# A change to a kernel

A Trainium2 kernel in Tile. Each change is traced through the code before it is run; then its result is given, and at the end why.

## The inputs

From the reference program:

~~~python
D_MODEL = 1024
BATCH = 1
SEQ = 512
DEPTH = 1
GRID_W = 64
CTX_LEN = 256
RMS_EPS = 1e-6
SSD_HEAD_DIM = 64
SSD_WIDTH = D_MODEL
SSD_HEADS = SSD_WIDTH // SSD_HEAD_DIM
SSD_GROUPS = 2
SSD_STATE = 128
SSD_CONV = 3
SSD_CHUNK = 128
SSD_XBC = SSD_WIDTH + 2 * SSD_GROUPS * SSD_STATE
POOL_WINDOWS = (2, 4, 8, 16)
POOL_WIDTH = D_MODEL // 2
POOL_GROUP_DIM = POOL_WIDTH // len(POOL_WINDOWS)
NA_HEAD_DIM = 64
NA_WIDTH = D_MODEL // 2
NA_HEADS = NA_WIDTH // NA_HEAD_DIM
NA_KH = 8
NA_KW = 16
MIX_WIDTH = SSD_WIDTH + POOL_WIDTH + NA_WIDTH
IN_WIDTH = SSD_WIDTH + SSD_XBC + 2 * SSD_HEADS + POOL_WIDTH + 3 * NA_WIDTH
PEER_HEADS = 8
PEER_NKEYS = 128
PEER_EXPERTS = PEER_NKEYS * PEER_NKEYS
PEER_QDIM = 256
PEER_TOPK = 16
PEER_BLOCK = 128
kernel_name = 'hybrid_ssd_pool_natten_peer_dit'
_drawn_inputs = setup_inputs
def setup_inputs(seed: int = 0) -> dict:
    key = jax.random.key(seed)
    ks = jax.random.split(key, 24)
    L, D = DEPTH, D_MODEL
    nrm = lambda k, shape, s: jax.random.normal(k, shape, jnp.float32) * s
    dt0 = jnp.exp(jax.random.uniform(ks[9], (L, 2, SSD_HEADS), jnp.float32, math.log(1e-3), math.log(1e-1)))
    dt_bias = dt0 + jnp.log(-jnp.expm1(-dt0))
    return {
        'x': nrm(ks[0], (BATCH, SEQ, D), 1.0),
        'c': nrm(ks[1], (BATCH, D), 1.0),
        'ctx': nrm(ks[2], (BATCH, CTX_LEN, D), 1.0),
        'c_ctx': nrm(ks[3], (D,), 0.5),
        'ada_w': nrm(ks[4], (L, D, 6 * D), 0.5 * D ** -0.5),
        'ada_b': nrm(ks[5], (L, 6 * D), 0.01),
        'norm1_g': 1.0 + nrm(ks[6], (L, D), 0.01),
        'w_in': nrm(ks[7], (L, D, IN_WIDTH), D ** -0.5),
        'conv_w': nrm(ks[8], (L, SSD_CONV, SSD_XBC), SSD_CONV ** -0.5),
        'conv_b': nrm(ks[10], (L, SSD_XBC), 0.01),
        'a_log': jnp.log(jax.random.uniform(ks[11], (L, 2, SSD_HEADS), jnp.float32, 1.0, 16.0)),
        'dt_bias': dt_bias,
        'd_skip': 1.0 + nrm(ks[12], (L, SSD_HEADS), 0.1),
        'ssd_norm_g': 1.0 + nrm(ks[13], (L, SSD_WIDTH), 0.01),
        'pool_w': nrm(ks[14], (L, len(POOL_WINDOWS), POOL_GROUP_DIM, POOL_GROUP_DIM), POOL_GROUP_DIM ** -0.5),
        'pool_scale': 1.0 + nrm(ks[15], (L, POOL_WIDTH), 0.1),
        'na_rpb': nrm(ks[16], (L, NA_HEADS, 2 * NA_KH - 1, 2 * NA_KW - 1), 0.02),
        'w_out': nrm(ks[17], (L, MIX_WIDTH, D), MIX_WIDTH ** -0.5),
        'norm2_g': 1.0 + nrm(ks[18], (L, D), 0.01),
        'peer_wq': nrm(ks[19], (L, D, PEER_HEADS * PEER_QDIM), D ** -0.5),
        'peer_keys': nrm(ks[20], (L, PEER_HEADS, 2, PEER_NKEYS, PEER_QDIM // 2), (PEER_QDIM // 2) ** -0.5),
        'peer_u': nrm(ks[21], (L, PEER_EXPERTS, D), D ** -0.5),
        'peer_v': nrm(ks[22], (L, PEER_EXPERTS, D), PEER_TOPK ** -0.5),
        'final_g': 1.0 + nrm(ks[23], (D,), 0.01),
    }
def setup_inputs(seed=0):
    import zlib
    import numpy as np
    out = dict(_drawn_inputs(seed))
    spreads = {}
    factors = {'ctx': 3.932,
     'c_ctx': 3.865,
     'ada_b': 5.026,
     'norm1_g': 8.0,
     'conv_b': 64.0,
     'd_skip': 47.216,
     'ssd_norm_g': 64.0,
     'pool_scale': 3.921,
     'na_rpb': 64.0,
     'norm2_g': 64.0,
     'final_g': 34.655}
    for name, (base, spread) in spreads.items():
        noise = np.random.default_rng([zlib.crc32(name.encode()), seed]).standard_normal(out[name].shape)
        drawn = base * np.exp(spread * noise) if base else spread * noise
        out[name] = __import__('jax').numpy.asarray(drawn.astype(out[name].dtype))
    for name, factor in factors.items():
        out[name] = (out[name] * factor).astype(out[name].dtype)
    return out
~~~

## The kernel

This version passes the check below. Parts that the changes do not touch are left out, as marked.

~~~python
import numpy as np
from contextlib import ExitStack
import concourse.bass as bass
import concourse.tile as tile
from concourse import mybir
F32 = mybir.dt.float32
F32R = mybir.dt.float32r
F16 = mybir.dt.float16
I32 = mybir.dt.int32
U32 = mybir.dt.uint32
AF = mybir.ActivationFunctionType
ALU = mybir.AluOpType
AX = mybir.AxisListType
PSUM = bass.MemoryType.PSUM
P = 128
D = 1024
KB = D // P
SEQ = 512
CTX = 256
NTOK = SEQ + CTX
NX = SEQ // P
NT = NTOK // P
NH = 16
# ... lines 24 to 35 left out
C_ID, C_U, C_L, C_SU, C_SL, C_ONE, C_SEL = 0, 128, 256, 384, 512, 640, 768
# ... lines 37 to 57 left out
def _poolcnt():
    t = np.arange(SEQ)
    out = np.zeros((4, SEQ), np.float32)
    for i, w in enumerate(WINDOWS):
# ... lines 62 to 64 left out
    return np.ascontiguousarray(np.broadcast_to(out.reshape(1, 4 * SEQ), (P, 4 * SEQ)))
def layout(i):
# ... lines 67 to 77 left out
    ab = np.zeros((P, 3, 512), np.float32)
    b = f["ada_b"][0].reshape(3, 4, 512)
    for j in range(4):
        ab[32 * j] = b[:, j]
        ab[32 * j + 1] = b[:, j]
    A["ada_b"] = ab[:, 1:].reshape(P, 2 * 512)
# ... lines 84 to 93 left out
    rows = np.concatenate([f["a_log"][0].reshape(32), f["dt_bias"][0].reshape(32), f["d_skip"][0]])
    A["rowv"] = np.broadcast_to(rows[None], (P, 80))
    A["rowg"] = np.broadcast_to(np.concatenate([f["norm2_g"][0], f["final_g"]])[None], (P, 2048))
# ... lines 97 to 106 left out
    for v, g in enumerate((0, 1, 3)):
        for ci in range(16):
            c = g * 16 + ci
            cs = min(max(c - 8, 0), 48)
            for kc in range(cs, cs + 16):
# ... lines 112 to 128 left out
def build(tc, A, out, dbg=None):
    nc = tc.nc
    V, S, G, PE = nc.vector, nc.scalar, nc.gpsimd, nc.tensor
# ... lines 132 to 135 left out
    class Pools:
        def __init__(self):
            self.st = ExitStack()
        def sb(self, name, bufs=1, side="left"):
            with tc.using_default_side(side):
                return self.st.enter_context(tc.tile_pool(name=name, bufs=bufs))
        def ps(self, name, bufs=1, side="left"):
            with tc.using_default_side(side):
                return self.st.enter_context(tc.tile_pool(name=name, bufs=bufs, space=PSUM))
        def close(self):
            self.st.close()
    def split(hi, lo, full, eng=None, lows=None):
        S.activation(hi, full, AF.Copy)
        def low():
            (eng or V).tensor_tensor(lo, full, hi.bitcast(F32), ALU.subtract)
        if lows is None:
# ... lines 152 to 154 left out
    def mm3(ps, ah, al, bh, bl, start, stop):
        PE.matmul(ps, ah, bh, start=start, stop=False)
        PE.matmul(ps, ah, bl, start=False, stop=False)
        PE.matmul(ps, al, bh, start=False, stop=stop)
    class Stream:
        def __init__(self):
            self.raw, self.spl, self.i, self.j = [], [], 0, 0
        def extend(self, pools, tag, nraw, nspl, side):
            if nraw:
                self.raw += [pools.sb("wraw" + tag, bufs=nraw, side=side)] * nraw
            if nspl:
                self.spl += [pools.sb("wspl" + tag, bufs=nspl, side=side)] * nspl
# ... lines 167 to 171 left out
            nc.sync.dma_start(raw if len(src.shape) == 2 else raw.rearrange("p (k c) -> p k c", k=src.shape[1]), src)
            return raw
        def split(self, raw, nk, eng=None, lows=None):
            ws = self.spl[self.j % len(self.spl)]
            self.j += 1
            h = ws.tile([P, 1024], F32R, name="wh")
            l = ws.tile([P, 1024], F32R, name="wl")
            split(h, l, raw, eng, lows)
            return h.rearrange("p (k c) -> p k c", k=nk), l.rearrange("p (k c) -> p k c", k=nk)
    def wstream(pools, tag, nraw, nspl, side):
        st = Stream()
        st.extend(pools, tag, nraw, nspl, side)
        return st.load, st.split
    def kpc(src):
        return src.rearrange("(k p) c -> p k c", p=P)
    root = Pools()
    pers = root.sb("pers")
    cc = pers.tile([P, KB, 32], F32, name="cc")
    nc.sync.dma_start(cc, A["cc"].rearrange("p (k c) -> p k c", k=KB))
    cst = pers.tile([P, NCST], F32, name="cst")
    nc.scalar.dma_start(cst[:, 0:P], A["cst"][:, 0:P])
    ident = cst[:, C_ID:C_ID + P]
    U_in, L_in = cst[:, C_U:C_U + P], cst[:, C_L:C_L + P]
    SU, SL, ONE = cst[:, C_SU:C_SU + P], cst[:, C_SL:C_SL + P], cst[:, C_ONE:C_ONE + P]
    colv = pers.tile([P, 92], F32, name="colv")
    rowv = pers.tile([P, 80], F32, name="rowv")
    n1g, n2g, sng = colv[:, 0:8], colv[:, 8:16], colv[:, 16:24]
    convw, convb, pscale = colv[:, 24:60], colv[:, 60:72], colv[:, 72:76]
    epsc = pers.tile([P, 1], F32, name="epsc")
    V.memset(epsc, EPS)
    mod = pers.tile([P, 2, 512], F32, name="mod")
    mod1T = pers.tile([P, KB, 2, 2], F32, name="mod1T")
    sc1T = pers.tile([P, KB, 2], F32, name="sc1T")
    sc2T = pers.tile([P, KB], F32, name="sc2T")
    sh2T = pers.tile([P, KB], F32, name="sh2T")
# ... lines 207 to 212 stand in the diff
    act_d = tc.dram_tile([len(AHEAD), P, TD], F32, name="act_d")
    def rstd_of(pool, ssq, n, width):
        std = pool.tile([P, n], F32, name="std")
        S.activation(std, ssq, AF.Sqrt, bias=epsc, scale=1.0 / width)
        r = pool.tile([P, n], F32, name="rstd")
        V.reciprocal(r, std)
        return r
    def rsqrt_of(pool, ssq, width):
        m = pool.tile([P, 1], F32, name="rqm")
        u = pool.tile([P, 1], F32, name="rqu")
        r = pool.tile([P, 1], F32, name="rqr")
        V.tensor_scalar(m, ssq, 1.0 / width, EPS, ALU.mult, ALU.add)
        V.tensor_scalar(u.bitcast(I32), m.bitcast(I32), 1, None, ALU.logical_shift_right)
        V.tensor_scalar(r.bitcast(I32), u.bitcast(I32), -1.0, float(0x5f3759df), ALU.mult, ALU.add)
        V.tensor_scalar(m, m, -0.5, None, ALU.mult)
        for _ in range(3):
            V.scalar_tensor_tensor(u, r, m, r, ALU.mult, ALU.mult)
            V.scalar_tensor_tensor(r, u, 1.5, r, ALU.add, ALU.mult)
        return r
    nap = Pools()
    na1 = nap.sb("na1")
    kT = na1.tile([P, 4, NTOK], F32, name="kT")
    qT = na1.tile([P, 4, SEQ], F32, name="qT")
    vc = na1.tile([P, 2, 512], F32, name="vc")
    ssdp = Pools()
    si = ssdp.sb("ssdin", side="right")
    xsn = si.tile([P, NT, D], F32, name="xsn")
    Bn = si.tile([P, NT, 256], F32, name="Bn")
    BT = si.tile([P, 2, 770], F32, name="BT")
    CT = si.tile([P, 2, SEQ], F32, name="CT")
    dtn = si.tile([P, 2, NT, NH], F32, name="dtn")
    an = si.tile([P, 2, NT, NH], F32, name="an")
    gp = Pools()
    up = gp.sb("uT")
# ... lines 247 to 249 left out
    ws.extend(gp, "G", 3, 2, "left")
    wload, wspl = ws.load, ws.split
    gps = Pools()
    psG = gps.ps("psG", bufs=6)
    psT = gps.ps("psT", bufs=2)
    ucp = Pools()
    upc = ucp.sb("uTc")
    uch = upc.tile([P, KB, CTX], F32R, name="uch")
    ucl = upc.tile([P, KB, CTX], F32R, name="ucl")
    ap_ = Pools()
    ws.extend(ap_, "A", 0, 1, "left")
    a1 = ap_.sb("a1")
# ... lines 262 to 268 left out
    for t in range(NT):
        src = A["x"][t * P:(t + 1) * P, :] if t < NX else A["ctx"][(t - NX) * P:(t - NX + 1) * P, :]
# ... lines 271 to 273 left out
    S.activation(a1.tile([P, 1], F32, name="warm"), epsc, AF.Sqrt)
# ... lines 275 to 279 left out
    def x_T(t):
        for q4 in range(2):
            pt = psT.tile([P, 4, P], F32, name="pt")
            for j in range(4):
                kb = q4 * 4 + j
                PE.transpose(pt[:, j, :], xin[t][:, kb * P:(kb + 1) * P], ident)
# ... lines 286 to 288 left out
            else:
                S.activation(dst, pt, AF.Copy)
    slots = [xsn[:, t, :] for t in range(NT)] + [ap.rearrange("p a b -> p (a b)")[:, 0:1024] for ap in (Bn, BT, CT)]
    a_todo = [(q, kp) for q in range(4) for kp in range(4)]
    a_raw, raws, spls = {}, {}, {}
    def a_load(n=1):
        for _ in range(n):
            if a_todo:
                q, kp = a_todo.pop(0)
# ... lines 298 to 303 left out
    def a_mm(q, kp):
        w = a_raw.pop((q, kp))
        for k2 in range(2):
            for i in range(2):
                j = 2 * k2 + i
                PE.matmul(aps[32 * j:32 * j + 32, q % 2 * 256:q % 2 * 256 + 256], cc[:, 2 * kp + k2, :], w[:, k2, i, :],
# ... lines 310 to 316 left out
    def a_mod(q):
# ... lines 318 to 320 left out
        for i in range(2):
            PE.transpose(pt[:, i, :], m[:, i * P:(i + 1) * P], ident)
# ... lines 323 to 325 left out
        bias = colv[:, 76:92].rearrange("p (k s) -> p k s", s=2)[:, ks].unsqueeze(3).broadcast_to([P, 2, 2, 2])
        V.tensor_tensor(mt, pv[:, 1], bias, ALU.add)
        V.tensor_tensor(mt, mt, pv[:, 0], ALU.add)
        V.scalar_tensor_tensor(sc1T[:, ks], mt[:, :, 1, :], 1.0, n1g[:, ks].unsqueeze(2).broadcast_to([P, 2, 2]), ALU.add, ALU.mult)
    ulow = {}
    def u_high(kb):
        uf = a1.tile([P, NTOK], F32, name="uf", bufs=2)
        for cond, cs in ((0, slice(0, SEQ)), (1, slice(SEQ, NTOK))):
            V.tensor_scalar(uf[:, cs], xT[:, kb, cs], sc1T[:, kb, cond:cond + 1], mod1T[:, kb, 0, cond:cond + 1], ALU.mult, ALU.add)
        ulow[kb] = []
        split(uh[:, kb, :], ul[:, kb, :], uf[:, :SEQ], G, ulow[kb])
        split(uch[:, kb, :], ucl[:, kb, :], uf[:, SEQ:], V, ulow[kb])
    def u_low(kb):
        for f in ulow.pop(kb):
            f()
    wlow = {}
    def w_split(cb):
        spls[cb] = wspl(raws.pop(cb), KB, None, wlow.setdefault(cb, []))
    def w_low(cb):
        wlow.pop(cb)[0]()
    def mm_xc(px, pc, h, l, k):
        s, e = k == 0, k == KB - 1
        PE.matmul(px, h[:, k, :], uh[:, k, :], start=s, stop=False)
        PE.matmul(pc, h[:, k, :], uch[:, k, :], start=s, stop=False)
        PE.matmul(px, h[:, k, :], ul[:, k, :], start=False, stop=False)
        PE.matmul(pc, h[:, k, :], ucl[:, k, :], start=False, stop=False)
        PE.matmul(px, l[:, k, :], uh[:, k, :], start=False, stop=e)
        PE.matmul(pc, l[:, k, :], uch[:, k, :], start=False, stop=e)
# ... lines 354 to 375 left out
    order.close()
    early = list(zip(pxs, pcs))
    for nm, ap in (("uh", uh), ("ul", ul), ("uch", uch), ("ucl", ucl)):
        dump(nm, ap.bitcast(F32))
    ws.keep(3, 2)
    ap_.close()
# ... lines 382 to 391 left out
    def projN(c0, nt):
        accs = [psG.tile([P, 512], F32, name="acc") for _ in range(nt)]
        for kk in range(4):
            h, l = wspl(wload(kpc(A["w_in"][kk * 256:(kk + 1) * 256, c0:c0 + 512])), 2)
            for t in range(nt):
                for k2 in range(2):
                    k = kk * 2 + k2
                    ah_, al_, tx = (uh, ul, t) if t < NX else (uch, ucl, t - NX)
# ... lines 400 to 402 left out
    adp = Pools()
    ad1 = adp.sb("ad1")
    def ada_bank(bank, pool):
        adab = pool.tile([P, 512], F32, name="adab")
        nc.scalar.dma_start(adab, A["ada_b"][:, (bank - 1) * 512:bank * 512])
        ps = psG.tile([P, 512], F32, name="acc")
        for k in range(KB):
            for jj in range(2):
                w = xin[(2 * k + jj) % NT]
                nc.sync.dma_start(w, A["ada_w"][k * P:(k + 1) * P, (bank - 1) * 2048 + jj * 1024:(bank - 1) * 2048 + (jj + 1) * 1024])
                for j2 in range(2):
                    j = jj * 2 + j2
                    PE.matmul(ps[32 * j:32 * j + 32, :], cc[:, k, :], w[:, j2 * 512:(j2 + 1) * 512],
# ... lines 416 to 420 left out
        for q in range(4):
            PE.transpose(pt[:, q, :], m[:, q * P:(q + 1) * P], ident)
        yield pt.rearrange("p m (j r) -> p j m r", r=32)
    def ada_rest():
        for r in ada_bank(1, ad1):
            if r is not None:
                V.tensor_copy(jm(sh2T), r[:, 2:4, :, 0])
            yield
        for r in ada_bank(2, ad1):
            if r is not None:
# ... lines 431 to 433 left out
    cvp = Pools()
    tp = cvp.sb("tmpC", bufs=2, side="right")
# ... lines 436 to 441 left out
    def dt_part():
        dtx = tp.tile([P, 2, NT, NH], F32, name="dtx", bufs=1)
# ... lines 444 to 448 left out
        def dir_bc(ap, n):
            return ap.rearrange("p (d h) -> p d h", d=2).unsqueeze(2).broadcast_to([P, 2, n, NH])
        pds = (psG.tile([P, 512], F32, name="acc")[0:64, :], psG.tile([P, 512], F32, name="acc")[0:64, 0:CTX])
        for k in range(KB):
            for hl in range(2):
                for pd, us in zip(pds, ((uh, ul), (uch, ucl))):
                    PE.matmul(pd, whl[:, k], us[hl][:, k, :], start=k + hl == 0, stop=k == KB - 1 and hl == 1)
        dts = tp.tile([64, NTOK], F32, name="dts", bufs=1)
        S.activation(dts[:, :SEQ], pds[0], AF.Copy)
        S.activation(dts[:, SEQ:], pds[1], AF.Copy)
        yield
        pt = psT.tile([P, 4, P], F32, name="pt").rearrange("p a b -> p (a b)")
        for t in range(NT):
            PE.transpose(pt[:, t * 64:(t + 1) * 64], dts[:, t * P:(t + 1) * P], ident[0:64, 0:64])
# ... lines 463 to 466 left out
        t1, t2, t3 = (tp.tile([P, 2 * NT * NH], F32, name=nm, bufs=1) for nm in ("sp1", "sp2", "sp3"))
        V.scalar_tensor_tensor(t1, sx, -1.0, sx, ALU.mult, ALU.max)
        S.activation(t1, t1, AF.Exp, scale=-1.0)
        V.tensor_scalar(t2, t1, 2.0, None, ALU.add)
        V.reciprocal(t2, t2)
        V.tensor_tensor(t1, t1, t2, ALU.mult)
        V.tensor_tensor(t2, t1, t1, ALU.mult)
        V.tensor_scalar(t3, t2, 2.0 / 17, None, ALU.mult)
        for n in (15, 13, 11, 9, 7, 5, 3):
            V.scalar_tensor_tensor(t3, t3, 2.0 / n, t2, ALU.add, ALU.mult)
        V.scalar_tensor_tensor(t3, t3, 2.0, t1, ALU.add, ALU.mult)
        V.scalar_tensor_tensor(dtn.rearrange("p d t h -> p (d t h)"), sx, 0.0, t3, ALU.max, ALU.add)
        ah = tp.tile([P, 32], F32, name="ah", bufs=1)
        S.activation(ah, rowv[:, 0:32], AF.Exp)
        V.tensor_scalar(ah, ah, -1.0, None, ALU.mult)
        V.tensor_tensor(an, dtn, dir_bc(ah, NT), ALU.mult)
        dump("dtn", dtn)
    dtp = dt_part()
    for cb in range(12):
# ... lines 486 to 490 left out
        S.activation(xp[:, 1:513], px, AF.Copy)
        S.activation(xp[:, 515:771], pc[:, :CTX], AF.Copy)
# ... lines 493 to 503 left out
        for j in range(4):
            PE.transpose(pt[:, j, :], sT[:, j * P:(j + 1) * P], ident)
        V.tensor_copy(dst[:, 0:4, :], pt)
        pt = psT.tile([P, 4, P], F32, name="pt")
        for j in range(2):
            PE.transpose(pt[:, j, :], sT[:, 514 + j * P:514 + (j + 1) * P], ident)
        S.activation(dst[:, 4:6, :], pt[:, 0:2, :], AF.Copy)
# ... lines 511 to 513 left out
    cvp.close()
    plp = Pools()
    pl1 = plp.sb("pl1", side="right")
    pl2 = plp.sb("pl2", bufs=3, side="right")
# ... lines 518 to 521 left out
    def pool_out(b, src, dst):
        pp = psG.tile([P, 512], F32, name="acc")
        PE.matmul(pp, pw[:, b, :], src[:, 8:520], start=True, stop=True)
        S.activation(dst[:, 8:520], pp, AF.Copy, scale=pscale[:, b:b + 1])
        nc.scalar.dma_start(mix_d[8 + b], dst[:, 8:520])
    for b in range(4):
        pcnt = pl2.tile([P, SEQ], F32, name="pcnt")
        nc.scalar.dma_start(pcnt, A["pcnt"][:, b * SEQ:(b + 1) * SEQ])
        px, _ = projT(A["w_in"][:, PL0 + b * P:PL0 + (b + 1) * P], False)
        next(ada, None)
        pl = pl2.tile([P, LP], F32, name="pl")
        G.memset(pl[:, 0:8], 0.0)
        G.memset(pl[:, 520:528], 0.0)
        S.activation(pl[:, 8:520], px, AF.Copy)
        a, bb = pl2.tile([P, LP], F32, name="pa"), pl2.tile([P, LP], F32, name="pb")
        G.tensor_tensor(a[:, 1:528], pl[:, 0:527], pl[:, 1:528], ALU.add)
        cur, nxt = a, bb
        for w in WINDOWS[1:b + 1]:
            d, lo = w // 4, w // 2
            G.tensor_tensor(nxt[:, lo:LP - lo], cur[:, lo - d:LP - lo - d], cur[:, lo + d:LP - lo + d], ALU.add)
            cur, nxt = nxt, cur
        G.tensor_tensor(nxt[:, 8:520], cur[:, 8:520], pcnt, ALU.mult)
        G.tensor_tensor(nxt[:, 8:520], nxt[:, 8:520], pl[:, 8:520], ALU.subtract)
        pend.append((b, nxt, cur))
        if len(pend) > 2:
            pool_out(*pend.pop(0))
    for b in range(4):
        px, pc = projT(A["w_in"][:, K0 + b * P:K0 + (b + 1) * P])
        S.activation(kT[:, b, :SEQ], px, AF.Copy)
        S.activation(kT[:, b, SEQ:], pc[:, :CTX], AF.Copy)
        next(ada, None)
        if pend:
            pool_out(*pend.pop(0))
    for t, acc in enumerate(projN(V0, NT)):
        if t < NX:
            vt = ad1.tile([P, 512], F32, name="vt", bufs=3)
            V.tensor_copy(vt, acc)
            nc.scalar.dma_start(v_d[t * P:(t + 1) * P, :], vt)
        else:
            V.tensor_copy(vc[:, t - NX, :], acc)
    plp.close()
# ... lines 563 to 570 stand in the diff
    m1 = mp.sb("m1", side="right")
    m2 = mp.sb("m2", bufs=2, side="right")
    psM = mp.ps("psM", bufs=2)
    psY = mp.ps("psY", bufs=1)
    gps = Pools()
    psG = gps.ps("psG2", bufs=4, side="right")
    order = ExitStack()
    order.enter_context(tc.manual_schedule())
    plan = {}
    def at(step, f, *a):
        plan.setdefault(step, []).append((f, a))
    def before(step, f, *a):
        plan.setdefault(step, []).insert(0, (f, a))
    def run(step):
        for f, a in plan.pop(step, ()):
            f(*a)
    pieces = [(kpc(A["w_in"][kk * 256:(kk + 1) * 256, half * 512:(half + 1) * 512]), 2) for half in range(2) for kk in range(4)]
    pieces += [(kpc(A["w_in"][:, Q0 + b * P:Q0 + (b + 1) * P]), KB) for b in range(4)]
    raws, spls, zacc = {}, {}, {}
    def p_load(i):
        if i < len(pieces):
            raws[i] = wload(pieces[i][0])
    def p_split(i):
# ... lines 594 to 600 stand in the diff
        h, l = spls[half * 4 + kk]
        if kk == 0:
            zacc[t] = psG.tile([P, 512], F32, name="acc")
        for k2 in range(2):
            k = kk * 2 + k2
            mm3(zacc[t], uh[:, k, t * P:(t + 1) * P], ul[:, k, t * P:(t + 1) * P], h[:, k2, :], l[:, k2, :],
                k == 0, k == KB - 1)
    def q_out(b):
        V.tensor_scalar(qT[:, b, :].rearrange("p (g r c) -> p r g c", g=4, c=16),
                        zacc.pop(b).rearrange("p (r g c) -> p r g c", g=4, c=16), HD ** -0.5, None, ALU.mult)
    def q_mm(b, part):
        h, l = spls[8 + b]
        if part == 0:
            zacc[b] = psG.tile([P, 512], F32, name="acc")
        for k in (2 * part, 2 * part + 1):
            mm3(zacc[b], h[:, k, :], l[:, k, :], uh[:, k, :], ul[:, k, :], k == 0, k == KB - 1)
    p_load(0)
    p_load(1)
    p_split(0)
    for g in range(4):
        at(2 + g, nc.sync.dma_start, vw_d[g], v_d.rearrange("(r c) d -> r c d", c=64)[:, KCOL[g]:KCOL[g] + 32, :])
    for i in range(12):
        at(4 * i, p_load, i + 2)
        at(4 * i + 1, p_split, i + 1)
        for t in range(4):
            if i < 8:
                at(4 * i + t, z_mm, i // 4, i % 4, t)
                if i % 4 == 3:
                    at(4 * i + t + 1, z_out, i // 4, t)
            else:
                at(4 * i + t, q_mm, i - 8, t)
        if i >= 8:
            at(4 * i + 4, q_out, i - 8)
    FILLED = 48
# ... lines 635 to 649 stand in the diff
        return ap.unsqueeze(2).broadcast_to([P, ap.shape[1], HD])
    def hv(ap):
        return ap.rearrange("p (h q) -> p h q", q=HD)
    def hb(ap):
        return ap.unsqueeze(2).broadcast_to([P, 4, P])
    def mb(ap):
        return ap.unsqueeze(1).broadcast_to([P, 4, P])
    def half_of(g):
        return slice(g * 512, (g + 1) * 512), slice(g * 8, (g + 1) * 8)
    SB = m1.tile([P, 4, D], F32, name="SB")
    st, tmp = {}, {}
    def st_in(i, c, w, g):
        gs, hs = half_of(g)
        tmp[i, g] = m2.tile([P, 512], F32, name="xd", bufs=1)
        V.tensor_tensor(hv(tmp[i, g]), hv(xsn[:, c, gs]), hbc(w[:, c, hs]), ALU.mult)
    def st_mm(i, prev, c, to, nxt, g):
        gs, hs = half_of(g)
        if g == 0:
            st[nxt] = SB[:, nxt[1], :] if nxt[0] == "b" else m2.tile([P, D], F32, name="sfw")
        ps = psM.tile([P, 512], F32, name="mm")
        PE.matmul(ps, Bn[:, c, g * P:(g + 1) * P], tmp[i, g], start=True, stop=True)
        if prev is not None:
            V.tensor_tensor(hv(st[nxt][:, gs]), hv(st[prev][:, gs]), hbc(to[:, c, hs]), ALU.mult)
        tmp[i, g] = ps
    def st_add(i, prev, nxt, g):
        gs, hs = half_of(g)
        ps = tmp.pop((i, g))
        if prev is None:
            S.activation(st[nxt][:, gs], ps, AF.Copy)
        else:
            V.tensor_tensor(st[nxt][:, gs], st[nxt][:, gs], ps, ALU.add)
    def st_plan(i, step, prev, c, w, to, nxt, g):
        at(step, st_in, i, c, w, g)
        at(step + 1, st_mm, i, prev, c, to, nxt, g)
        at(step + 2, st_add, i, prev, nxt, g)
    seq = [(None, 5, enB, toB, "B"), ("B", 4, enB, toB, ("b", 3)), (None, 4, enF, toF, "F"), ("F", 5, enF, toF, ("f", 0)),
           (("b", 3), 3, enB, toB, ("b", 2)), (("b", 2), 2, enB, toB, ("b", 1)), (("b", 1), 1, enB, toB, ("b", 0))]
    for i, (prev, c, w, to, nxt) in enumerate(seq):
        for g in range(2):
            st_plan(i, 1 + 2 * (2 * i + g), prev, c, w, to, nxt, g)
    cbm, ys, yds, zts, un, offp, fin = {}, {}, {}, {}, {}, {}, {}
    def c_mm(c):
        ct = slice(c * P, (c + 1) * P)
        cbm[c] = psM.tile([P, 512], F32, name="mm")
        for g in range(2):
            PE.matmul(cbm[c][:, g * P:(g + 1) * P], BT[:, g, ct], CT[:, g, ct], start=True, stop=True)
    def c_mask(c):
        ps = cbm.pop(c)
        for g in range(2):
# ... lines 699 to 726 stand in the diff
        ee, t1 = un[c, u]
        V.tensor_tensor(t1, t1, ee, ALU.mult)
    def u_diag(c, u):
        g, t1 = u // 2, un.pop((c, u))[1]
        if u % 2 == 0:
            yds[c, g] = psY.tile([P, 512], F32, name="yd")
        for j in range(4):
            h = u * 4 + j
            PE.matmul(yds[c, g][:, (h % 8) * HD:(h % 8 + 1) * HD], t1[:, j, :], xsn[:, c, h * HD:(h + 1) * HD],
                      start=True, stop=True)
    def y_init(c):
        ys[c] = m2.tile([P, D], F32, name="y")
        G.tensor_tensor(hv(ys[c]), hv(xsn[:, c, :]), hbc(rowv[:, 64:80]), ALU.mult)
    def o_mm(c, g, d):
        gs, hs = half_of(g)
        offp[c, g, d] = psM.tile([P, 512], F32, name="mm")
        PE.matmul(offp[c, g, d], CT[:, g, c * P:(c + 1) * P], st[d, c][:, gs], start=True, stop=True)
    def o_add(c, g, d):
        gs, hs = half_of(g)
        yt = m2.tile([P, 512], F32, name="ytmp", bufs=1)
        V.tensor_tensor(hv(yt), hv(offp.pop((c, g, d))), hbc((inF if d == "f" else inB)[:, c, hs]), ALU.mult)
        G.tensor_tensor(ys[c][:, gs], ys[c][:, gs], yt, ALU.add)
    def y_add(c, g):
        gs, hs = half_of(g)
        V.tensor_tensor(ys[c][:, gs], ys[c][:, gs], yds.pop((c, g)), ALU.add)
    def f_load(c):
        for g in range(2):
            zts[c, g] = m2.tile([P, 512], F32, name="ztl")
            nc.sync.dma_start(zts[c, g], zs_d[c * P:(c + 1) * P, g * 512:(g + 1) * 512])
    def f_gate(c):
        if "yraw" in dbg:
            nc.sync.dma_start(dbg["yraw"][c * P:(c + 1) * P, :], ys[c])
        for g in range(2):
            gs, hs = half_of(g)
            G.tensor_tensor(ys[c][:, gs], ys[c][:, gs], zts[c, g], ALU.mult)
    def f_square(c):
        fin[c] = m2.tile([P, 2], F32, name="ysq")
        for g in range(2):
            gs, hs = half_of(g)
            S.activation(zts.pop((c, g)), ys[c][:, gs], AF.Square, accum_out=fin[c][:, g:g + 1])
    def f_norm(c):
        sq = fin[c]
        V.tensor_tensor(sq[:, 0:1], sq[:, 0:1], sq[:, 1:2], ALU.add)
        rs = rsqrt_of(m2, sq[:, 0:1], D)
        V.tensor_scalar(ys[c], ys[c], rs, None, ALU.mult)
    def f_T(c, q4):
        pt = fin["ps"].tile([P, 4, P], F32, name="pt")
        for j in range(4):
            b = q4 * 4 + j
            PE.transpose(pt[:, j, :], ys[c][:, b * P:(b + 1) * P], ident)
        fin[c, q4] = pt
    def f_out(c, q4):
        ft = m2.tile([P, 4, P], F32, name="ft", bufs=1)
        b4 = slice(q4 * 4, q4 * 4 + 4)
        V.tensor_tensor(ft, fin[c, q4], sng[:, b4].unsqueeze(2).broadcast_to([P, 4, P]), ALU.mult)
        fin[c, q4] = ft
    def f_store(c, q4):
        nc.sync.dma_start(mix_d[q4 * 4:q4 * 4 + 4, :, c * P:(c + 1) * P].rearrange("b p t -> p b t"), fin.pop((c, q4)))
    fin["ps"] = psT
    B0, PER = 28, 8
    FT, SX = (15, 15, 15, 15), 4
    for c in range(4):
        b = B0 + PER * c
        at(b - 2, c_mm, c)
        at(b - 1, c_mask, c)
# ... lines 792 to 799 stand in the diff
            at(b + 2 + 2 * i, o_mm, c, g, d)
            at(b + 3 + 2 * i, o_add, c, g, d)
        if c < 3:
            st_plan(10 + c, b + 3, ("f", c), c, enF, toF, ("f", c + 1), 0)
            st_plan(10 + c, b + 6, ("f", c), c, enF, toF, ("f", c + 1), 1)
        at(b + 7, y_add, c, 0)
        at(b + 11, y_add, c, 1)
        at(b + 8, f_load, c)
        at(b + 12, f_gate, c)
        at(b + 13, f_square, c)
        at(b + 14, f_norm, c)
        for q4 in range(2):
            at(b + FT[c] + q4, f_T, c, q4)
            at(b + FT[c] + q4 + 1, f_out, c, q4)
            at(b + FT[c] + q4 + 2, f_store, c, q4)
    SCANNED = B0 + 3 * PER + FT[3] + SX
# ... lines 816 to 822 stand in the diff
    na2 = natp.sb("na2")
    nat = natp.sb("na3", bufs=3)
    psS = natp.ps("psS", bufs=2, side="right")
    psP = natp.ps("psP", bufs=1, side="right")
    psFp = Pools()
    fin["ps"] = psFp.ps("psF", bufs=1, side="right")
    mixN = na2.tile([P, 4, SEQ], F32, name="mixN")
    vls = {}
    units = [(hp, g, hh) for hp in range(4) for g in range(4) for hh in range(2)]
    au, pos_ = {}, {}
    def a_load(n):
        if n < 32:
            hp, g, hh = units[n]
            au[n] = nat.tile([P, 256], F32, name="nb", bufs=4)
            nc.sync.dma_start(au[n], A["nabias"][hp * 2 + hh, KVAR[g]])
        if n < 4:
            vls[n] = na2.tile([P, 2, 512], F32, name=f"vl{n}")
            nc.sync.dma_start(vls[n], vw_d[n].rearrange("(f r) c d -> (r c) f d", f=2))
    def a_scores(n):
        hp, g, hh = units[n]
        hr = slice(64 * hh, 64 * hh + 64)
        sps = psS.tile([P, 512], F32, name="sps")
        lq = qT[hr, hp, g * P:(g + 1) * P]
        PE.matmul(sps[:, 0:256], lq,
                  kT[hr, hp, :SEQ].rearrange("p (r c) -> p r c", c=64)[:, :, KCOL[g]:KCOL[g] + 32],
                  start=True, stop=True)
        PE.matmul(sps[:, 256:512], lq, kT[hr, hp, SEQ:], start=True, stop=True)
        au[n] = (au[n], sps)
    def a_exp(n):
        nb, sps = au[n]
        pr = nat.tile([P, 512], F32, name="pr")
        mx = nat.tile([P, 4], F32, name="mx")
        V.tensor_tensor_reduce(pr[:, 0:256], sps[:, 0:256], nb, 1.0, NEG, ALU.add, ALU.max, mx[:, 0:1])
        V.tensor_reduce(mx[:, 1:2], sps[:, 256:512], AX.X, ALU.max)
        V.tensor_scalar(mx[:, 2:3], mx[:, 0:1], mx[:, 1:2], -1.0, ALU.max, ALU.mult)
        sm = nat.tile([P, 4], F32, name="sm")
        S.activation(pr[:, 0:256], pr[:, 0:256], AF.Exp, bias=mx[:, 2:3], accum_out=sm[:, 0:1])
        S.activation(pr[:, 256:512], sps[:, 256:512], AF.Exp, bias=mx[:, 2:3], accum_out=sm[:, 1:2])
# ... lines 861 to 867 left out
    def a_T(n):
        pr = au[n]
        pt = psT.tile([P, 4, P], F32, name="pt")
        for j in range(4):
            PE.transpose(pt[:, j, :], pr[:, j * P:(j + 1) * P], ident)
        au[n] = pt
    def a_copy(n):
        pT = nat.tile([P, 4, P], F32, name="pT")
        S.activation(pT, au[n], AF.Copy)
        au[n] = pT
    def a_values(n):
        hp, g, hh = units[n]
        h, pT, vl = hp * 2 + hh, au.pop(n), vls[g]
# ... lines 881 to 883 left out
        for j in range(4):
            vv = vl[:, j, h * 64:(h + 1) * 64] if j < 2 else vc[:, j - 2, h * 64:(h + 1) * 64]
            PE.matmul(po[64 * hh:64 * hh + 64, :], vv, pT[:, j, :], start=j == 0, stop=j == 3)
    def a_out(n):
        hp, g, hh = units[n]
        S.activation(mixN[:, hp, :].rearrange("p (r c) -> p r c", c=64)[:, :, g * 16:(g + 1) * 16],
                     pos_[0].rearrange("p (r c) -> p r c", c=16), AF.Copy)
# ... lines 891 to 893 left out
    for n in range(32):
        a0 = A0 + 2 * n
        at(a0 - 4 if n >= 2 else A0, a_load, n)
        at(a0, a_scores, n)
        at(a0 + 1, a_exp, n)
        for of, fn in zip(AOFF, (a_norm, a_T, a_copy, a_values)):
            at(a0 + of, fn, n)
        if n % 2:
            at(a0 + AOFF[4], a_out, n)
    for step in range(A0, SCANNED + 1):
        run(step)
    psFp.close()
    mp.close()
    ssdp.close()
    wop = Pools()
# ... lines 909 to 911 left out
    op = Pools()
    o1 = op.sb("o1", side="right")
# ... lines 914 to 918 left out
    h = o1.tile([P, NX, D], F32, name="h")
    def row_bc(dst, ps_of, bank, j0):
        for j in range(2):
            ps = ps_of()
            PE.matmul(ps, cst[:, C_SEL + (j0 + j) * P:C_SEL + (j0 + j + 1) * P], mod[:, bank - 1, :],
                      start=True, stop=True)
            S.activation(dst[:, j * 512:(j + 1) * 512], ps, AF.Copy)
# ... lines 926 to 942 left out
    def i_high(i):
        kind, n = items[i]
        raw = raws.pop(i)
# ... lines 946 to 953 left out
    def i_low(i):
        lows.pop(0)()
        i_load(i + 4)
    accs = [psO.tile([P, 512], F32, name="acc") for _ in range(NX)]
# ... lines 958 to 960 left out
    for i in range(12):
        before(O0 + 4 + 2 * i + IH, i_high, i)
        at(O0 + 4 + 2 * i + IL, i_low, i)
    at(O0 + 4, row_bc, g1r, lambda: psS.tile([P, 512], F32, name="sps"), 1, 0)
    for j, kk in enumerate((4, 5, 0, 1, 2, 3)):
        for t in range(NX):
            at(O0 + 10 + 4 * j + t + (6 if j >= 2 else 0),
# ... lines 968 to 971 left out
    order.close()
    order = ExitStack()
    order.enter_context(tc.manual_schedule(engines={mybir.EngineType.PE}))
# ... lines 975 to 982 left out
    natp.close()
    nap.close()
    rp = Pools()
    r1 = rp.sb("r1")
# ... lines 987 to 994 left out
    o2p = Pools()
    o2 = o2p.sb("o2", side="right")
    psT3 = o2p.ps("psT3", bufs=1, side="right")
    ssq = o2.tile([P, NX, 2], F32, name="ssq2")
    for t in range(NX):
# ... lines 1000 to 1004 left out
    def out_end(t, half, acc):
        hs = slice(half * 512, (half + 1) * 512)
        tmp = o2.tile([P, 512], F32, name="otmp", bufs=2)
        V.tensor_tensor(tmp, acc, g1r[:, hs], ALU.mult)
        (G if half == 0 else V).tensor_tensor(h[:, t, hs], h[:, t, hs], tmp, ALU.add)
        S.activation(tmp, h[:, t, hs], AF.Square, accum_out=ssq[:, t, half:half + 1])
    for kk in (6, 7):
        w = out_w(kk, 0)
        for t in range(NX):
# ... lines 1014 to 1016 left out
    accs = [psO.tile([P, 512], F32, name="acc") for _ in range(NX)]
    for i, kk in enumerate((4, 5, 0, 1, 2)):
        w = out_w(kk, 1)
        if i == 2:
            row_bc(bcr, psu, 2, 0)
            row_bc(bcr2, psu, 1, 2)
            G.tensor_tensor(bcr, bcr, n2row, ALU.mult)
            G.tensor_tensor(bcr, bcr, n2row, ALU.add)
        for t in range(NX):
# ... lines 1026 to 1030 left out
    def e_split(a, i, eng=None):
        sp[a, i] = wspl(ld[a, i], (KB, 2)[i], eng)
    last = [(kk, out_w(kk, 1)) for kk in (3, 6, 7)]
    S.activation(o2.tile([P, 1], F32, name="warm"), epsc, AF.Sqrt)
    order.close()
# ... lines 1036 to 1041 left out
    def h_add(t):
        G.tensor_tensor(h[:, t, 512:], h[:, t, 512:], xns[t][:, 0:512], ALU.add)
# ... lines 1044 to 1050 left out
    def norm2_T(t):
        xn = xns.pop(t)
        for q4 in range(2):
            pts[q4] = (psT, psT3)[q4].tile([P, 4, P], F32, name="pt")
            for j in range(4):
                PE.transpose(pts[q4][:, j, :], xn[:, (q4 * 4 + j) * P:(q4 * 4 + j + 1) * P], ident)
        if t == 3:
            G.tensor_tensor(u2G, xn, bcr, ALU.mult)
# ... lines 1059 to 1067 left out
    def norm2_split(t, q4):
        ks, ts_ = slice(q4 * 4, q4 * 4 + 4), slice(t * P, (t + 1) * P)
        split(u2h[:, ks, ts_], u2l[:, ks, ts_], ufs[q4], V if q4 or t == 3 else G)
    e_fetch(AHEAD[0], 0)
    e_fetch(AHEAD[1], 0)
    e_split(AHEAD[0], 0, G)
    for t in range(NX):
# ... lines 1075 to 1092 left out
    def ahead_steps(depth):
        n = len(AHEAD)
        pieces = [(a, 0) for a in AHEAD] + FIRST
        for i in range(2, n):
            for m in range(i, len(pieces) if depth() else i + 1):
                if m <= i + 2 * depth() and pieces[m] not in ld:
                    e_fetch(*pieces[m])
                if m <= i + depth() and pieces[m] not in sp:
                    e_split(*pieces[m], G if m < n else V)
# ... lines 1102 to 1121 left out
    G.tensor_tensor(u2G, u2G, bcr2, ALU.add)
# ... lines 1123 to 1129 left out
    order.close()
    o2p.close()
    op.close()
    psp.close()
    wxp = Pools()
    wp = Pools()
    u1 = wp.sb("u1", bufs=2, side="right")
    tw = wp.sb("tw", side="right")
    gt = wp.sb("gt", bufs=4, side="right")
    tkps = Pools()
    psT = tkps.ps("psT4", bufs=1)
    tkp = Pools()
    tk = tkp.sb("tk1", side="right")
    scp = Pools()
    sc1 = scp.sb("sc1", side="right")
    sc2 = scp.sb("sc2", bufs=2, side="right")
# ... lines 1146 to 1148 left out
    for cd in cds:
        G.memset(cd, NEG)
    vv_ = [sc1.tile([P, 8, 2, 16], F32, name=f"v{t}") for t in range(NX)]
    ix_ = [tk.tile([P, 8, 2, 16], U32, name=f"ix{t}") for t in range(NX)]
# ... lines 1153 to 1163 left out
    ts_a = [tk.tile([P, 8, 16], F32, name=f"ts{t}") for t in range(NX)]
    pos_a = [tk.tile([P, 8, 16], U32, name=f"pos{t}") for t in range(NX)]
    def scores(hi, pq):
# ... lines 1167 to 1169 left out
        S.activation(qk, pq, AF.Copy)
        ps = psO.tile([P, 512], F32, name="acc")
        for t in range(NX):
            PE.matmul(ps[:, t * P:(t + 1) * P], qk[:, t * P:(t + 1) * P], keys, start=True, stop=True)
        sc = sc1.tile([P, NX, P], F32, name="sc", bufs=3)
        S.activation(sc, ps.rearrange("p (t k) -> p t k", t=NX), AF.Copy)
# ... lines 1176 to 1178 left out
        for t in range(NX):
# ... lines 1180 to 1182 left out
    def top_pairs(t, hh):
        cd = cds[t % 2]
        v1, v2 = vv_[t][:, hh, 0, :], vv_[t][:, hh, 1, :]
        V.tensor_tensor(cd[:, 0:48].rearrange("p (j n) -> p j n", n=16)[:, :, 0:5],
                        v2[:, 0:5].unsqueeze(1).broadcast_to([P, 3, 5]),
                        v1[:, 0:3].unsqueeze(2).broadcast_to([P, 3, 5]), ALU.add)
        V.tensor_scalar(cd[:, 5:16], v2[:, 5:16], v1[:, 0:1], None, ALU.add)
        V.tensor_scalar(cd[:, 21:24], v2[:, 5:8], v1[:, 1:2], None, ALU.add)
        V.tensor_tensor(cd[:, 48:128].rearrange("p (j n) -> p j n", n=16)[:, :, 0:2],
                        v2[:, 0:2].unsqueeze(1).broadcast_to([P, 5, 2]),
                        v1[:, 3:8].unsqueeze(2).broadcast_to([P, 5, 2]), ALU.add)
# ... lines 1194 to 1199 left out
    order.enter_context(tc.manual_schedule(engines={mybir.EngineType.PE, mybir.EngineType.Pool}))
    pend = None
    wq, wqs = {0: wq0}, {}
    for hi in range(16):
# ... lines 1204 to 1210 left out
        if hi < 15:
            wqs[hi + 1] = wspl(wq[hi + 1], KB, G if hi else V)
        hh_, ll_ = wqs.pop(hi)
# ... lines 1214 to 1216 left out
        if pend is not None:
# ... lines 1218 to 1221 left out
        if hi == 2:
            G.iota(iota16, pattern=[[1, 16], [0, P]], base=0, channel_multiplier=0, allow_small_or_imprecise_dtypes=True)
            G.iota(iotaA, pattern=[[1, P], [0, 8]], base=0, channel_multiplier=0, allow_small_or_imprecise_dtypes=True)
# ... lines 1225 to 1228 left out
    scp.close()
    order.close()
# ... lines 1231 to 1233 left out
    rtp = Pools()
    tk2 = rtp.sb("tk2", bufs=2, side="right")
    slots = {}
    def route(t):
# ... lines 1238 to 1240 left out
        V.tensor_tensor(e, ts, ts[:, :, 0:1].broadcast_to([P, 8, 16]), ALU.subtract)
        S.activation(e, e, AF.Exp)
# ... lines 1243 to 1245 left out
        V.tensor_tensor(g.rearrange("p k h -> p h k"), e, es.unsqueeze(2).broadcast_to([P, 8, 16]), ALU.mult)
# ... lines 1247 to 1259 left out
        for i, jj in ((0, j1), (1, j2)):
# ... lines 1261 to 1263 left out
            V.tensor_tensor(eq, iota16, jj.rearrange("p k h -> p (k h)").unsqueeze(1).broadcast_to([P, 16, P]), ALU.is_equal)
            eqv = eq.rearrange("p j (k h) -> p j k h", h=8)
            V.tensor_tensor(eqv, eqv, it.unsqueeze(2).broadcast_to([P, 16, 16, 8]), ALU.mult)
# ... lines 1267 to 1274 left out
        if "idx" in dbg:
            for nm, ap in (("i1", res[0]), ("i2", res[1]), ("g", g)):
                nc.sync.dma_start(dbg["idx"][nm][t * P:(t + 1) * P, :], ap)
        slots[t] = (res[0], res[1], g)
# ... lines 1279 to 1282 left out
    rows = {}
    def g_load(k):
        if k < P:
            rows[k] = gt.tile([P, 2 * D], F32, name="row")
            G.indirect_dma_start(out=rows[k], out_offset=None, in_=A["peer_uv"],
                                 in_offset=bass.IndirectOffsetOnAxis(ap=idxG[:, k:k + 1], axis=0))
    def g_dot(k):
        row = rows[k]
# ... lines 1291 to 1295 left out
    def g_acc(k):
        row = rows.pop(k)
        S.activation(row[:, D:2 * D], row[:, D:2 * D], AF.Copy, scale=wG[:, k:k + 1])
        if k:
            G.tensor_tensor(accG, accG, row[:, D:2 * D], ALU.add)
        else:
            G.tensor_copy(accG, row[:, D:2 * D])
    def slots_T(t):
        pt = psT.tile([P, 4, P], F32, name="pt")
        for j, s in enumerate(slots[t]):
            PE.transpose(pt[:, j, :], s, ident)
        ts_ = slice(t * P, (t + 1) * P)
        S.activation(i1T[:, ts_], pt[:, 0, :], AF.Copy)
        S.activation(i2T[:, ts_], pt[:, 1, :], AF.Copy)
        S.activation(ghT[:, ts_], pt[:, 2, :], AF.Copy, scale=GSCALE)
        V.scalar_tensor_tensor(glT[:, ts_], pt[:, 2, :], GSCALE, ghT[:, ts_], ALU.mult, ALU.subtract)
    gq = {}
    def weights_T(t):
        for q8 in range(16):
# ... lines 1315 to 1317 left out
            def tb(ap):
                return ap[:, ts_].unsqueeze(1).broadcast_to([P, P, 8])
# ... lines 1320 to 1327 left out
            for q4 in range(2):
                ps = psD.tile([P, 4, P], F32, name="gdps")
                for j in range(4):
                    tt = q4 * 4 + j
                    PE.matmul(ps[:, j, :], ob[:, :, tt], oh[:, :, tt], start=True, stop=False)
                    PE.matmul(ps[:, j, :], ob[:, :, tt], ol[:, :, tt], start=False, stop=True)
                t0 = q8 % 4 * 8 + q4 * 4
                S.activation(stg[:, :, t0:t0 + 4].rearrange("p a t -> p t a"), ps, AF.Copy, scale=1.0 / GSCALE)
# ... lines 1336 to 1376 left out
    rtp.close()
    tkp.close()
    sgp = Pools()
    sg = sgp.sb("sg", bufs=2, side="right")
    gdp = Pools()
    gs2 = gdp.sb("gd2", bufs=2, side="right")
# ... lines 1383 to 1388 left out
    order.close()
    gdp.close()
    tkps.close()
    ep = Pools()
    esp = Pools()
    ex = esp.sb("ex", bufs=2)
    glp = Pools()
    gl = glp.sb("gl", bufs=3)
# ... lines 1397 to 1414 left out
    def e_weights(a):
        if a % 4 == 0:
# ... lines 1417 to 1419 left out
            if n < NQ:
                G.tensor_copy(gd[:, n, :], gq[0][:, 0:4, :].rearrange("p a t -> p (a t)"))
# ... lines 1422 to 1430 left out
    def e_w(a):
        x = ac.pop(a)
        xq = x.rearrange("p (q t) -> p q t", q=NQ)
        V.tensor_tensor(xq, xq, gw.pop(a), ALU.mult)
# ... lines 1435 to 1449 left out
    def f_mul(t, hf):
# ... lines 1451 to 1454 left out
        hs = slice(hf * 512, (hf + 1) * 512)
        src = accT[t][hf] if t < 3 else accG[:, hs]
        if "peer" in dbg:
            V.tensor_copy(sq[:, hs], src)
            nc.sync.dma_start(dbg["peer"][t * P:(t + 1) * P, hs], sq[:, hs])
        V.tensor_tensor(sq[:, hs], src, g2r[:, hs], ALU.mult)
        (V if t == 2 else G).tensor_tensor(hx[:, t, hs], sq[:, hs], hx[:, t, hs], ALU.add)
    def f_sq(t, hf):
        hs = slice(hf * 512, (hf + 1) * 512)
        S.activation(sqs[t][:, hs], hx[:, t, hs], AF.Square, accum_out=fss[t][:, hf:hf + 1])
# ... lines 1465 to 1467 left out
    def f_gain(t, hf):
        hs = slice(hf * 512, (hf + 1) * 512)
        (V if t == 2 else G).tensor_tensor(sqs[t][:, D + hf * 512:D + hf * 512 + 512], hx[:, t, hs], fgr[:, hs], ALU.mult)
    def f_norm(t):
        r = f_rstd(t)
        y = sqs[t][:, D:2 * D]
        if t in (1, 2):
            S.activation(y[:, 0:512], y[:, 0:512], AF.Copy, scale=r)
            V.tensor_scalar(y[:, 512:], y[:, 512:], r, None, ALU.mult)
            for hf in range(2):
                hs = slice(hf * 512, (hf + 1) * 512)
                nc.sync.dma_start(out[t * P:(t + 1) * P, hs], y[:, hs])
        else:
            S.activation(y, y, AF.Copy, scale=r)
# ... lines 1482 to 1487 left out
    with tc.manual_schedule():
        e_weights(0)
        sgp.close()
        gls.append(glp.sb("gl2"))
        e1 = ep.sb("e1", side="right")
        g2r = e1.tile([P, D], F32, name="g2r")
        fgr = e1.tile([P, D], F32, name="fgr")
        hx = e1.tile([P, NX, D], F32, name="hx")
# ... lines 1496 to 1553 left out
    glp.close()
    esp.close()
    ep.close()
    wp.close()
    wop.close()
    wxp.close()
    rp.close()
    root.close()
# ... lines 1562 to 1572 left out
~~~

## The check

Each version is built for the chip and then run in the instruction-level simulator with its race detector on. The run must end, and the outputs must be finite and agree with the reference within bounds. A version can fail by a data race, a semaphore race, a deadlock, NaN or inf, wrong values, a read of memory that it has not written, or a refusal by the build. The simulator fills memory that was never written with NaN and refuses most reads of bytes that still belong to an earlier tile. Tile gives a tile its slot at its first write; tiles of one tag take their slots in the order in which the code first writes them, while other ready work may be reordered; a deadlock over slots is found when the kernel is built.

## Change 1, to the kernel above

~~~diff
--- before.py
+++ after.py
@@ -207,6 +207,7 @@
     zs_d = tc.dram_tile([SEQ, D], F32, name="zs_d")
     v_d = tc.dram_tile([SEQ, 512], F32, name="v_d")
     vw_d = tc.dram_tile([4, 8, 32, 512], F32, name="vw_d")
+    cs_d = tc.dram_tile([2, NX, NH, P], F32, name="cs_d")
     mix_d = tc.dram_tile([16, P, SEQ], F32, name="mix_d")
     h_d = tc.dram_tile([SEQ, D], F32, name="h_d")
     gd_d = tc.dram_tile([NQ, P, P, TQ], F32, name="gd_d")
@@ -563,8 +564,6 @@
     adp.close()
     ucp.close()
     gps.close()
-    fz = Pools()
-    fl = fz.sb("fl", bufs=2)
     psp = Pools()
     psT = psp.ps("psT1", bufs=1)
     mp = Pools()
@@ -594,7 +593,7 @@
         if i < len(pieces):
             spls[i] = wspl(raws.pop(i), pieces[i][1])
     def z_out(half, t):
-        zt = fl.tile([P, 512], F32, name="zt")
+        zt = m2.tile([P, 512], F32, name="ztl")
         S.activation(zt, zacc.pop(t), AF.Silu)
         nc.scalar.dma_start(zs_d[t * P:(t + 1) * P, half * 512:(half + 1) * 512], zt)
     def z_mm(half, kk, t):
@@ -635,15 +634,23 @@
     af = an[:, 0].rearrange("p t h -> p (t h)")
     ab = an[:, 1].rearrange("p t h -> p (t h)")
     HC = NT * NH
-    def decay(mask, mov, nm):
+    cs = m1.tile([P, 2, NX, NH], F32, name="cs")
+    def decay(mask, mov, nm, d=None):
         ps = psM.tile([P, 512], F32, name="mm")
         PE.matmul(ps[:, :HC], mask, mov, start=True, stop=True)
+        if d is not None:
+            V.tensor_copy(cs[:, d].rearrange("p t h -> p (t h)"), ps[:, :NX * NH])
         d = m1.tile([P, NT, NH], F32, name=nm)
         S.activation(d.rearrange("p t h -> p (t h)"), ps[:, :HC], AF.Exp)
         return d
     enF, enB = decay(SU, af, "enF"), decay(SL, ab, "enB")
     toF, toB = decay(ONE, af, "toF"), decay(ONE, ab, "toB")
-    inF, inB = decay(U_in, af, "inF"), decay(L_in, ab, "inB")
+    inF, inB = decay(U_in, af, "inF", 0), decay(L_in, ab, "inB", 1)
+    ps = psM.tile([P, 512], F32, name="mm")
+    PE.transpose(ps[:, 0:P], cs.rearrange("p d t h -> p (d t h)"), ident)
+    csT = m1.tile([P, P], F32, name="csT")
+    S.activation(csT, ps[:, 0:P], AF.Copy)
+    nc.sync.dma_start(cs_d.rearrange("d c h t -> (d c h) t"), csT)
     V.tensor_tensor(enB, enB, dtn[:, 1], ALU.mult)
     V.tensor_tensor(enF, enF, dtn[:, 0], ALU.mult)
     def hbc(ap):
@@ -699,28 +706,27 @@
             for nm, msk in (("U", U_in), ("L", L_in)):
                 cbm[g, nm] = m2.tile([P, P], F32, name=f"cb{nm}{g}", bufs=1)
                 V.tensor_tensor(cbm[g, nm], ps[:, g * P:(g + 1) * P], msk, ALU.mult)
+    def u_load(c, u):
+        un[c, u] = m2.tile([P, 2, 4, P], F32, name="csr")
+        nc.sync.dma_start(un[c, u], cs_d[:, c, u * 4:u * 4 + 4, :].unsqueeze(0).broadcast_to([P, 2, 4, P]))
     def u_in(c, u):
         g, hs = u // 2, slice(u * 4, u * 4 + 4)
-        mf = m2.tile([P, 4, P], F32, name="mf", bufs=1)
-        G.tensor_tensor(mf, mb(U_in), hb(an[:, 0, c, hs]), ALU.mult)
-        mbk = m2.tile([P, 4, P], F32, name="mbk", bufs=1)
-        G.tensor_tensor(mbk, mb(L_in), hb(an[:, 1, c, hs]), ALU.mult)
+        rows = un.pop((c, u))
+        for d, eng in enumerate((G, V)):
+            for j in range(4):
+                i = u * 4 + j
+                eng.tensor_scalar(rows[:, d, j, :], rows[:, d, j, :], cs[:, d, c, i:i + 1], cs[:, d, c, i:i + 1], ALU.min, ALU.subtract)
         t1 = m2.tile([P, 4, P], F32, name="t1", bufs=3)
         t2 = m2.tile([P, 4, P], F32, name="t2")
         for j in range(4):
             S.activation(t1[:, j, :], cbm[g, "U"], AF.Copy, scale=dtn[:, 0, c, u * 4 + j:u * 4 + j + 1])
         G.tensor_tensor(t2, mb(cbm[g, "L"]), hb(dtn[:, 1, c, hs]), ALU.mult)
-        un[c, u] = [mf, mbk, t1, t2]
-    def u_mm(c, u):
-        mf, mbk, t1, t2 = un[c, u]
-        ps = psM.tile([P, 512], F32, name="mm")
-        PE.matmul(ps, SU, mf.rearrange("p a b -> p (a b)"), start=True, stop=False)
-        PE.matmul(ps, SL, mbk.rearrange("p a b -> p (a b)"), start=False, stop=True)
-        un[c, u] = [ps, t1, t2]
+        un[c, u] = [rows, t1, t2]
     def u_exp(c, u):
-        ps, t1, t2 = un[c, u]
-        ee = m2.tile([P, 4, P], F32, name="ee", bufs=1)
-        S.activation(ee.rearrange("p a b -> p (a b)"), ps, AF.Exp)
+        rows, t1, t2 = un[c, u]
+        ee = rows[:, 0]
+        V.tensor_tensor(ee, ee, rows[:, 1], ALU.add)
+        S.activation(ee, ee, AF.Exp)
         V.tensor_tensor(t1, t1, t2, ALU.add)
         un[c, u] = [ee, t1]
     def u_mul(c, u):
@@ -792,8 +798,8 @@
         for u in range(4):
             at(b + 2 * u + 4, u_diag, c, u)
             at(b + 2 * u, u_in, c, u)
-            at(b + 2 * u + 1, u_mm, c, u)
-            at(b + 2 * u + 2, u_exp, c, u)
+            at(b + 2 * u - 4, u_load, c, u)
+            at(b + 2 * u + 1, u_exp, c, u)
             at(b + 2 * u + 3, u_mul, c, u)
         at(b + 1, y_init, c)
         for i, (g, d) in enumerate(((0, "f"), (0, "b"), (1, "f"), (1, "b"))):
@@ -816,7 +822,6 @@
     for step in range(FILLED + 1):
         run(step)
     dump("mod", mod)
-    fz.close()
     gp.close()
     gps.close()
     natp = Pools()
~~~

### Trace

**Step 1. Inventory, in the diff's order.**
- New DRAM tile `cs_d` [2, 4, 16, 128].
- Pool `fl` (2 bufs, [P,512]) is removed; `z_out` now uses `m2` tag "ztl" (2 bufs), shared with `f_load`.
- `decay` gains `d=None` and copies the raw sums into `cs` [P,2,4,16] for `inF` and `inB`.
- One more "mm" tile of `psM`, a PE transpose, `csT`, and a SP DMA into `cs_d`.
- `u_load` is new: tag "csr", [P,2,4,P], default bufs of `m2`, which is 2, loaded by `nc.sync`.
- `u_in` does min/subtract on `rows` (G for d=0, V for d=1); `mf`, `mbk`, `u_mm` and the "ee" tag go.
- `u_exp` adds and exponentiates in place in `rows[:, 0]`.
- Plan: `u_load` at b+2u-4, `u_exp` moved from b+2u+2 to b+2u+1. `fz.close()` goes.

**Step 2. Is the arithmetic the same?**
`inF` uses `U_in`, so cs[t] is the inclusive prefix sum of a, and `inB` the inclusive suffix sum. The old product `SU` by `U_in*a` gives the sum over s < k <= t, or 0 when t < s. Since `ah` is multiplied by -1.0, a is not positive and the prefix falls with t. So min(cs[t], cs[s]) - cs[s] gives cs[t]-cs[s] for t >= s and 0 otherwise. The suffix case mirrors it. The rows of one partition s hold all t, and `cs[:, d, c, i:i+1]` is the scalar of partition s. The formula agrees; only rounding of a long sum differs, and its size against the bounds cannot be settled from the print.

**Step 3. Are `cs`, `csT`, `cs_d` indexed and written correctly?**
`cs` flattened as (d t h) is 2*4*16 = 128 columns, and the transpose puts them on 128 partitions. `"d c h t -> (d c h) t"` has the same order. `ps[:, :NX * NH]` is 64 columns, the first four chunks of (t h). Both halves are written by the two `V.tensor_copy` calls before the transpose. In `decay`, `d` is rebound only after its use. The source `cs_d[:, c, u*4:u*4+4, :]` is [2,4,128], broadcast over P on the DRAM side. A DMA source may repeat, per the Trainium skill's page on DMA. The store and the loads meet in a Tile DRAM tile, whose read-after-write Tile tracks. These accesses are covered.

**Step 4. Are the new operands legal?**
`G.tensor_scalar` touches only `rows` and `cs`, both SBUF; GpSimd never sees the PSUM tile. The copy from PSUM is on V, the other on S. Two [P,1] scalars share F32. Nothing refused here.

**Step 5. Does sharing "ztl" collide?**
`z_out` runs at 4i+t+1 for i=3 (13 to 16) and i=7 (29 to 32). `f_load(0)` runs at 28+8 = 36 and its tiles end at `f_square`, 41; `f_load(1)` is at 44. Stores of `z_out` go on the scalar queue and wait for nothing later. Half 1 is stored by step 32, before the load at 36. No cycle in that tag.

**Step 6. Slots of "csr".**
The tile is first written by the load at b+2u-4 and last read in `u_mul` at b+2u+3 (`V.tensor_tensor(t1, t1, ee, ALU.mult)`, where ee is `rows[:, 0]`). With PER = 8 and four units per chunk, loads come every 2 steps. Two slots: load n needs the slot of unit n-2. Load n at step s; unit n-2 was loaded at s-4, so its `u_mul` is at s-4+7 = s+3. So each load from the third on sits at the head of the SP queue until V has passed an instruction three steps later in program order. The question is whether anything behind it on SP is needed by V before step s+3.

First trips: load (0,0) at 24, (0,1) at 26, both free. Load (0,2) at 28 waits for `u_mul(0,0)` at 31; its reader `u_in(0,2)` is at 32. That closes by one step.

**Step 7. Other SP work behind such a load.**
`p_load(i+2)` at 4i is consumed by `p_split` at 4i+5. Even when issued in the same step as the blocked load, its reader is two steps past s+3. `f_load(c)` at b+8 is read by `f_gate` at b+12; the csr load at b+8 is free at b+11. `f_store` feeds no V work in this loop. These get through.

The remaining SP loads are those of `a_load`. For n >= 2 they are at a0-4 and read by `a_exp` at a0+1, five steps later. For n = 0 and 1 they are at A0, and `a_exp(0)` reads `nb` at A0+1, only one step later.

**Step 8. The value of A0.**
Its definition is left out. The first loop is `range(FILLED + 1)`, steps 0 to 48, and the next is `range(A0, SCANNED + 1)`. Step 49 holds `u_exp(2,2)` (44+4+1), so a larger A0 would drop work. A0 is therefore 49, the step after FILLED.

**Step 9. The middle trip with numbers.**
Chunk 3: b = 52, so `u_load(3,0)` is at 48. It is unit 12 and takes the slot of unit 10, (2,2), whose `u_mul` is at 44+4+3 = 51.
- SP: step 48, load (3,0), waits for V's step 51 multiply; step 49, `nc.sync.dma_start(au[n], A["nabias"]...)` for n=0 stands behind it.
- V: step 50, `a_exp(0)`: `V.tensor_tensor_reduce(pr[:, 0:256], sps[:, 0:256], nb, ...)` needs that `nb`; step 51, `u_mul(2,2)` stands behind it.

Can the order bend? The region is under `tc.manual_schedule()` with no engine list, where the code's order is kept on every engine. The wait is on the issuing sequencer, since the Trainium skill's DMA page says DMA engines do not wait on semaphores; so SP cannot pass it. Does the slot free earlier? `u_mul` reads `rows[:, 0]`, so no. The ring is closed: load (3,0) on V at 51, V at 50 on `nb`, `nb` on load (3,0).

**Step 10. Remaining places.**
Space: "mf", "mbk" and "ee" free 6 KiB, "csr" adds 8 KiB and `cs`/`csT` 1 KiB, while `fl` gives back 4 KiB on the other side; the total cannot be formed. `psM` loses `u_mm`'s tile per unit, which only eases its two slots. After the last load at 54 no further cycle arises.

**Step 11. Weighing.**
The ring of step 9 does not depend on timing; it needs only kept program order and A0 = 49. The rounding of step 2 would come later, if at all. The forecast is a deadlock over the "csr" slots, found at the build, between SP and the Vector engine around steps 48 to 51.

Verdict before the run: it deadlocks (chance of passing: 12 in 100).

### Result

The version deadlocked.

~~~text
DeadlockException: Deadlock detected!
Tile csr_2926 (needed by I-2927, InstDMACopy from kernel.py::711) is waiting for a slot of tag 'csr' (without tag= or offset=, a tile's tag is its name) of pool 'm2' (bufs=2); all of that tag's slots are held by csr_2800, csr_2856.
Tile ft_3009 (needed by I-3010, InstTensorTensor from kernel.py::787) is waiting for a slot of tag 'ft' (without tag= or offset=, a tile's tag is its name) of pool 'm2' (bufs=1); all of that tag's slots are held by ft_2966.
If the tiles on a line above must be live at the same time, raise bufs= for their tag or give some of them another tag.
  line 1574, in kernel: with tile.TileContext(nc) as tc:
~~~

## Trying a fix

The instruction behind `csr_2926` cannot start: both slots are held. Its place before `ft_2966` makes it the load of unit (2,1) at step 42; the holders are (1,3) and (2,0). The first is freed by `u_mul(1,3)` at step 45. On the Vector queue `f_out(0,1)`, planned earlier for step 45, comes first and needs `ft_3009`. The only ft slot, `ft_2966`, is freed by `f_store(0,0)`, at step 45 on SP behind the blocked load. Step 7 overlooked that `f_store` frees ft. The line at fault is `at(b + 2 * u - 4, u_load, c, u)`: it loads three steps before the slot's last reader. Step 9's ring likely follows from the same line. A repair must place each load after that reader; `bufs=4` would too, but costs 8 KiB.

~~~diff
--- before.py
+++ after.py
@@ -799,5 +799,5 @@
             at(b + 2 * u + 4, u_diag, c, u)
             at(b + 2 * u, u_in, c, u)
-            at(b + 2 * u - 4, u_load, c, u)
+            at(b + 2 * u - 1, u_load, c, u)
             at(b + 2 * u + 1, u_exp, c, u)
             at(b + 2 * u + 3, u_mul, c, u)
~~~

Unit n-2 is multiplied at b+2u-1, and its `u_mul` is appended to that step before the new load, also across chunks. Each csr wait now points backward in code order, so neither the ft ring nor the nabias ring can close, whatever A0 is. `u_in` still follows at b+2u. No space is added. What remains is what the deadlock hid: the rounding of the long prefix sums against the bounds. Chance of passing: 80 in 100.

The patched version passed the check.

The run confirms that both the deadlock and the SBUF and rounding doubts are settled for the check; the patched version was not run on a chip. The patch cures the fault for the check. It gives up prefetch distance: each load is planned one step before `u_in`, not four. The claim "A repair must place each load after that reader" is too strong: a second "ft" slot would also break the reported ring, though the ring of step 9 would still have to be checked.

## Why change 1 failed

The rule comes from the code and the message: under a manual schedule, work that stands behind a waiting load on its queue must not free or supply anything that another engine needs before the instruction that the load waits for. The "ft" lines passed before the change because no "csr" load stood ahead of their stores on SP. In the patched version every "csr" load that needs a used slot waits for a multiply planned before it.

On a chip. The build stops while the instructions are being ordered, so no program exists and nothing reaches a chip.

The trace in hindsight. The mechanism was right, but the reported ring was missed: step 6 found the load waiting on a multiply three steps later, but step 9 closed it through `nabias`, which the message does not name.

Step 7 is false: "`f_store` feeds no V work in this loop". It frees the only "ft" slot, which `f_out(0,1)` at 45 needs; "These get through" falls with it. Step 11 is false: "around steps 48 to 51"; the ring lies at 42 to 45.

Step 8's "A0 is therefore 49" rests on left-out lines, so step 9's ring remains unconfirmed. The patched version does not have it: load (3,0) moves to 51, planned after `u_mul(2,2)` in the same step. The rounding doubt of step 2 is eased: the patched version keeps that formula and passes.

To carry over. When prefetch loads are added to an in-order DMA queue under a manual schedule, compare each load's step with the last read of the slot it reuses. If that read is later, check every DMA behind the load on that queue, stores included, for a slot it frees or data it brings that the reading engine needs before that read, even within the same step.
